# A change to a kernel

A Trainium2 kernel in raw Bass. Each change is traced through the code before it is run; then its result is given, and at the end why.

## The inputs

From the reference program:

~~~python
D_MODEL = 1024
BATCH = 1
SEQ = 1024
DEPTH = 1
N_META = 16
GRID_W = 64
HEAD_DIM = 64
N_Q_HEADS = 8
N_KV_HEADS = 2
GQA_GROUP = N_Q_HEADS // N_KV_HEADS
ATTN_WIDTH = N_Q_HEADS * HEAD_DIM
KV_WIDTH = N_KV_HEADS * HEAD_DIM
FOURIER_GROUPS = 8
FOURIER_GROUP_DIM = 64
FOURIER_WIDTH = FOURIER_GROUPS * FOURIER_GROUP_DIM
MIX_WIDTH = FOURIER_WIDTH + ATTN_WIDTH
IN_WIDTH = 2 * FOURIER_WIDTH + ATTN_WIDTH + 2 * KV_WIDTH + ATTN_WIDTH
SPLIT_POINTS = (FOURIER_WIDTH, 2 * FOURIER_WIDTH, 2 * FOURIER_WIDTH + ATTN_WIDTH,
                2 * FOURIER_WIDTH + ATTN_WIDTH + KV_WIDTH,
                2 * FOURIER_WIDTH + ATTN_WIDTH + 2 * KV_WIDTH)
Q_BLOCK = 128
ROPE_THETA = 10000.0
AXIS_ROT_DIM = HEAD_DIM // 2
AXIS_N_FREQ = AXIS_ROT_DIM // 2
EPS = 1e-6
ATT_HEADS = 8
ATT_WIDTH = ATT_HEADS * HEAD_DIM
CONV_GROUPS = 8
CONV_WIDTH = D_MODEL - ATT_WIDTH
CONV_K = 3
FFN_CONV_K = 3
D_FF = 2816
RMS_EPS = 1e-6
_drawn_inputs = setup_inputs
def setup_inputs(seed=0):
    out = dict(first_inputs(seed))
    for name, value in second_inputs(seed + 1).items():
        if name != "x":
            out[name + "_2"] = value
    return out
def setup_inputs(seed=0):
    import zlib
    import numpy as np
    out = dict(_drawn_inputs(seed))
    spreads = {}
    factors = {'b_fmix': 4.271, 'q_norm_g': 8.0, 'k_norm_g': 8.0}
    for name, (base, spread) in spreads.items():
        noise = np.random.default_rng([zlib.crc32(name.encode()), seed]).standard_normal(out[name].shape)
        drawn = base * np.exp(spread * noise) if base else spread * noise
        out[name] = __import__('jax').numpy.asarray(drawn.astype(out[name].dtype))
    for name, factor in factors.items():
        out[name] = (out[name] * factor).astype(out[name].dtype)
    return out
~~~

## The kernel

This version passes the check below. Parts that the changes do not touch are left out, as marked.

~~~python
from contextlib import ExitStack
import concourse.bass as bass
import numpy as np
from concourse import mybir
F32 = mybir.dt.float32
F32R = mybir.dt.float32r
ALU = mybir.AluOpType
ACT = mybir.ActivationFunctionType
AX = mybir.AxisListType.X
P = 128
D = 1024
KT = D // P
N_TOK = 1024
TT = N_TOK // P
META = 16
POS = N_TOK + META
EPS = 1e-6
DH = 64
HEADS = 8
KV_HEADS = 2
GROUP = HEADS // KV_HEADS
FW = 512
# ... lines 23 to 28 left out
WCH = 1024
KEYS = 1044
KPART = KEYS // 3
KTILES = 9
FF = 2816
FT = FF // P
PAIR = 2 * P
# ... lines 36 to 41 stand in the diff
A_GATE_PAIRS = (2, 3, 2, 3)
GATE1 = 1792
STEPS = HEADS * TT
GATES = [(kind, f) for f in range(KT) for kind in ("ga", "gc")]
# ... lines 46 to 61 left out
C_AGATE = C_Q + 4
C_OUT = C_AGATE + 4
C_V2 = C_OUT + 8
# ... lines 65 to 75 left out
T_KV = T_DFT + 32
T_Q = T_KV + KTILES
T_OUT = T_Q + TT
# ... lines 79 to 111 left out
        first = 2 * TT * s - 1 if s else 0
# ... lines 113 to 148 left out
def tm_signals():
# ... lines 150 to 152 left out
    groups += [(KTILES, C_KV + 2), (TT, C_Q + 4), (TT, C_OUT + 4), (TT, C_OUT + 8), (TT, C_V2 + 4),
               (TT, C_OUT2 + 4), (TT, C_OUT2 + 8)]
    out, count = [], 0
    for units, used in groups:
        for u in range(units):
            if used is not None and u == units - 1:
                out.append(("w_used", used))
# ... lines 160 to 162 left out
    return out
SEMS = """
x_in0 x_in1 x_in2 x_in3 x_in4 x_in5 x_in6 x_in7 x_in8
zero_set w_staged0 w_staged1 w_hi w_split w_used tm_mm tm_free fm_free nt_in0 nt_in1 nt_xn nt_mm nt_hi nt_free
# ... lines 167 to 174 stand in the diff
gl_in0 gl_in1 gl_sig br_mm mg_free mg_t mr_hi mr_done
gains2_in xr_in0 xr_in1 x2_out x2_stored
dn_mm up_half up_c up_s up_g up_f dn_hi dn_lo dn_ya dn_yv gains3_in xf_in0 xf_in1 f_out f_stored
""".split()
def two_block_kernel(nc, a, const, scratch, out):
    ctx = ExitStack()
    with ctx:
        S = {name: ctx.enter_context(nc.semaphore(name)) for name in SEMS}
        TM = tm_signals()
        base = (nc.sbuf_base + 63) // 64 * 64
        def at(name, shape, first, dt=F32):
# ... lines 186 to 189 left out
        WS = at("w_staging", [P, 2, SLOT], 0)
# ... lines 191 to 194 left out
        SS = at("sumsq", [P, 16], c0 + 288)
        LN = at("ln", [P, 16], c0 + 304)
        YY = at("rsqrt_guess", [P, 16], c0 + 320)
        MM = at("mean", [P, 16], c0 + 336)
        YA = at("newton_a", [P, 16], c0 + 352)
        YB = at("newton_b", [P, 16], c0 + 368)
# ... lines 201 to 213 left out
        for block_uses, first in (((N_U, N_A1), R2 + 10240), ((N_A2, N_A4), R2 + 8192)):
# ... lines 215 to 243 left out
        KV = at("k_v", [P, KTILES, PAIR], R2 + 5632)
# ... lines 245 to 247 left out
        VV = at("v_hi_ones_lo", [P, KTILES, KV_HEADS, 3 * DH], R2 + 12368, F32R)
# ... lines 249 to 256 left out
        AG = at("a_gate", [P, 2, FW], T0 + 2088)
        RC = at("row_sum_inv", [DH, FW], T0 + 3112)
        OT = at("attended", [P, 4, PAIR], T0 + 3624)
        PT = at("probs_t", [P, 2, KTILES, 4 * P], R1, F32R)
        MIXA = at("mixed_a", [P, 2, 4, N_TOK], R1 + 9216, F32R)
# ... lines 262 to 277 left out
        AT = at("att_out", [P, 2, PAIR], B + 21504)
# ... lines 279 to 302 left out
        JUNK3 = at("junk3", [P, D], R1 + 11264)
        PB = ctx.enter_context(nc.psum_tensor("psum", [P, 8, 512], F32))
        def pair(d):
            return PB[:, 2 * d:2 * d + 2, :].rearrange("p b n -> p (b n)")
# ... lines 307 to 313 stand in the diff
            return WR[:, c % 4, 0, :], WR[:, c % 4, 1, :]
        def plain(r):
            return r.bitcast(F32)
        def tokens_of(u):
            return (META + P * u, P) if u < TT else (0, META)
        def pair_place(p):
            r = DH * (p // 4 % 2)
            return slice(r, r + DH), slice(PAIR * (p % 4), PAIR * (p % 4) + PAIR), p % 4
        def turned(i):
            return sum(stick_tile(x) // 4 + 1 for x in range(i))
        def down_ready(eng, half, t):
            if t < 3:
                eng.wait_ge(S["dn_mm"], 3 * half + t + 1)
            else:
                eng.wait_ge(S["w_used"], C_DOWN + FT * (half + 1))
# ... lines 329 to 339 left out
        def mix_ready(eng, u, h):
            if h:
                eng.wait_ge(S["w_used"], C_MIX + u + 1)
# ... lines 343 to 374 left out
        def _(sp):
# ... lines 376 to 380 left out
            for n, c in enumerate(ORDER):
                if c == 2:
                    small_loads(sp)
                if c == C_BR:
                    sp.wait_ge(S["vh_set"], HEADS)
                    sp.wait_ge(S["vh_hi"], HEADS)
                    for b in range(2):
                        sp.wait_ge(S[f"at_st{b}"], 16 * (PAIRS // 4 * 3 // 2))
                    for f in range(3):
                        sp.dma_start(ATR[:, f, :], scratch["att"][P * f:P * f + P, :]).then_inc(S["as_in"], 16)
                if c == C_BR + 1:
                    sp.wait_ge(S["z_mm"], STEPS)
# ... lines 393 to 402 left out
                for first, src in parts:
                    size = int(np.prod(src.shape[1:]))
                    dst = WS[:, n % 2, first:first + size]
                    if len(src.shape) == 3:
                        dst = dst.rearrange("p (k n) -> p k n", k=src.shape[1])
                    sp.dma_start(dst, src).then_inc(S[f"w_staged{n % 2}"], 16)
            with sp.Fori(1, FT) as j:
                for s in range(2):
                    sp.wait_ge(S["w_split"], j * 2 + (C_UP + s - 1))
                    sp.dma_start(WS[:, s, 0:WCH].rearrange("p (k n) -> p k n", k=KT),
                                 up[:, :, bass.ds(j * P + s * FF, P)]).then_inc(S[f"w_staged{s}"], 16)
            down = a["w_down_2"][0].rearrange("(k p) n -> p k n", p=P)
            for half in range(2):
                with sp.Fori(0, FT // 2) as j:
                    for s in range(2):
                        sp.wait_ge(S["w_split"], j * 2 + (C_DOWN + FT * half + s - 1))
                        sp.dma_start(WS[:, s, 0:WCH].rearrange("p (k n) -> p k n", k=1),
                                     down[:, bass.ds(j * 2 + s, 1), :]).then_inc(S[f"w_staged{s}"], 16)
        @block.gpsimd
        def _(pool):
            def split(c, s, hi, lo, width, staged, free):
                pool.wait_ge(S[f"w_staged{s}"], staged)
                if free is not None:
                    pool.wait_ge(S["w_used"], free)
                w = width - 8
                pool.tensor_tensor(hi[:, w:width], WS[:, s, w:width], ZERO[:, :], ALU.add)
                pool.tensor_scalar(hi[:, 0:w], WS[:, s, 0:w], 1.0, 0.0, ALU.mult, ALU.add).then_inc(S["w_hi"], 1)
                pool.wait_ge(S["w_hi"], c + 1)
                pool.tensor_tensor(lo[:, 0:width], WS[:, s, 0:width], plain(hi[:, 0:width]),
                                   ALU.subtract).then_inc(S["w_split"], 1)
# ... lines 433 to 438 left out
                split(c, c % 2, *slot(c), w_dram[c][0], staged[c % 2], c - 3 if c >= 4 else None)
            pool.wait_ge(S["nt_mm"], N_A1 + KTILES)
            pool.memset(plain(VV[:, TT, :, :]), 0.0).then_inc(S["vv_set"], 1)
# ... lines 442 to 447 stand in the diff
                    with pool.Fori(0, whole // 4) as i:
                        for k in range(4):
                            c = c_from + k
                            split(i * 4 + c, c % 2, *slot(c), WCH,
                                  i * (32 * parts) + (staged[c % 2] + 16 * parts * (k // 2 + 1)), i * 4 + (c - 3))
                    for x in range(2):
                        staged[x] += 8 * parts * whole
                for c in range(c_from + whole, c_to):
# ... lines 456 to 474 stand in the diff
                c = ORDER[n] if n < len(ORDER) else n
                staged[n % 2] += 16
                if c == C_UP + 2:
                    pool.wait_ge(S["nt_xn"], N_A4 + TT)
                if c in (C_UP, C_UP + 1):
                    split(n, n % 2, SIDE[:, c - C_UP, 0, :], SIDE[:, c - C_UP, 1, :], WCH, staged[n % 2], C_OUT2)
                else:
                    split(n, n % 2, *slot(c), WCH, staged[n % 2], c - 3)
            run(C_UP + 4, C_END, 1)
        @block.tensor
        def _(pe):
# ... lines 486 to 490 left out
            def three(dst, sh, sl, mh, ml, first, last):
                pe.matmul(dst, sh, mh, start=first, stop=False)
                pe.matmul(dst, sh, ml, start=False, stop=False)
                return pe.matmul(dst, sl, mh, start=False, stop=last)
# ... lines 495 to 502 left out
            def tm_units(t0, units, c0, chunks, ncols, stat, before=None, after=None, follows=False, lead=1):
                def part(u, j):
                    n, ins = t0 + u, None
                    if j == 0:
                        if before is not None:
                            before(u)
                        if u >= 4 or follows:
                            pe.wait_ge(S["tm_free"], n - 3)
                    if u == 0:
                        pe.wait_ge(S["w_split"], turn_of(c0 + j) + 1)
                    mh, ml = slot(c0 + j)
                    for q in range(WCH // ncols):
                        k = j * (WCH // ncols) + q
                        sh, sl = stat(u, k)
                        ins = three(PB[0:sh.shape[1], tm_bank(n), 0:ncols], sh, sl, mh[:, q * ncols:(q + 1) * ncols],
                                    ml[:, q * ncols:(q + 1) * ncols], k == 0, k == KT - 1)
                    if u == units - 1:
                        ins.then_inc(S["w_used"], 1)
                    elif j == chunks - 1:
                        ins.then_inc(S["tm_mm"], 1)
                for j in range(chunks):
                    for u in range(lead):
                        part(u, j)
                if after is not None:
                    for u in range(lead):
                        after(u)
                for u in range(lead, units - 2):
                    for j in range(chunks):
                        part(u, j)
                    if after is not None:
                        after(u)
                for j in range(chunks):
                    part(units - 2, j)
                    part(units - 1, j)
                if after is not None:
                    after(units - 2)
                    after(units - 1)
            def fm_unit(c, mov, banks, between=None, halves=range(2)):
                pe.wait_ge(S["w_split"], c + 1)
                sh, sl = slot(c)
                for h in halves:
                    for k in range(KT):
# ... lines 545 to 547 left out
                        if h == 1 and k == KT - 1:
                            ins.then_inc(S["w_used"], 1)
# ... lines 550 to 600 left out
            def kv_unit(u):
# ... lines 602 to 605 left out
                for j in range(2):
# ... lines 607 to 613 left out
                    if u == KTILES - 1:
                        ins.then_inc(S["w_used"], 1)
                    elif j:
                        ins.then_inc(S["tm_mm"], 1)
            def turn_k(u):
                rows = tokens_of(u)[1]
                pe.wait_ge(S["pr_rope"], u + 1)
                if u >= 2:
                    pe.wait_ge(S["kv_kll"], 2 * (u - 1))
                for g in range(KV_HEADS):
                    ins = pe.transpose(turned_k(u)[:, g, 0:rows], KRQ[0:rows, u % 2, DH * g:DH * g + DH], IDENT[0:rows, 0:rows])
                ins.then_inc(S["pr_t"], 1)
            def turn_q(u):
                pe.wait_ge(S["pr_rope"], KTILES + u + 1)
                if u >= 2:
                    pe.wait_ge(S["pr_done"], u - 1)
                elif u == 0:
                    pe.wait_ge(S["kv_kll"], 2 * KTILES)
# ... lines 632 to 636 left out
                ins.then_inc(S["pr_t"], 1)
# ... lines 638 to 657 left out
            settle(tm=T_Q + TT - 2)
            fm_unit(C_AGATE, a1_half, A_GATE_PAIRS[0])
            turn_q(TT - 2)
            settle(tm=T_Q + TT)
# ... lines 662 to 665 left out
            def scores(i):
                h, t = divmod(i, TT)
                for b in range(3):
                    if i:
                        pe.wait_ge(S["sc_exp"], 3 * i - 2 + b)
# ... lines 671 to 673 left out
                ins.then_inc(S["sc_mm"], 1)
            def turn_probs(i):
                pe.wait_ge(S["sc_exp"], 3 * i + 3)
                for g in range(3):
                    if i:
                        pe.wait_ge(S["pt_lo"], 3 * (i - 1) + g + 1)
                    for kt in range(4 * g, min(4 * g + 4, KTILES)):
                        first, rows = tokens_of(kt)
                        ins = pe.transpose(PB[0:rows, 3 + g, P * (kt % 4):P * (kt % 4) + P],
                                           PR[:, i % 2, first:first + rows], IDENT[:, :])
                    ins.then_inc(S["pt_mm"], 1)
            def attend(p, part):
                g = p // 4 // GROUP
                if part == 0:
                    pe.wait_ge(S["pt_lo"], 6 * (p + 1))
# ... lines 689 to 701 stand in the diff
            settle(fm=U_AGATE + 2)
            fm_unit(C_AGATE + 3, a1_half, A_GATE_PAIRS[3], halves=range(1))
            scores(1)
            settle(fm=U_AGATE + 3)
            turn_probs(0)
            fm_unit(C_AGATE + 3, a1_half, A_GATE_PAIRS[3], halves=range(1, 2))
            for i in range(2, HEADS * TT + 3):
                if i < HEADS * TT:
                    scores(i)
                if i <= HEADS * TT:
                    turn_probs(i - 1)
                if i == 3:
# ... lines 714 to 728 stand in the diff
                return (A2[:, x, k, P * u:P * u + P] for x in range(2))
            def a2_half(k, h):
                return (A2[:, x, k, FW * h:FW * (h + 1)] for x in range(2))
            tm_units(T_V2, TT, C_V2, 4, FW, a2_stat, follows=True,
                     before=lambda u: pe.wait_ge(S["nt_free"], N_A2 + u + 1),
# ... lines 734 to 736 left out
            def mix(count):
                nonlocal at_unit, at_matmul
                for _ in range(count):
# ... lines 740 to 750 left out
                    if m == UNIT // 2 - 1:
                        ins.then_inc(S["w_used" if h else "mix_half"], 1)
# ... lines 753 to 755 left out
            def stick_scores(i):
# ... lines 757 to 764 left out
                for b in range((n + FW - 1) // FW):
                    lo, hi = FW * b, min(n, FW * (b + 1))
# ... lines 767 to 911 left out
        def _(act):
            chain = [0]
            jobs = [0, 0]
            def mark(ins):
                chain[0] += 1
                ins.then_inc(S["a_chain"], 1)
                return chain[0]
# ... lines 919 to 950 left out
            def u_out(t):
                first, rows = tokens_of(t)
                act.wait_ge(S["nt_mm"], t + 1)
                act.activation(UT[:, :, first:first + rows], pair_tiles(t % 2)[:, :, 0:rows],
                               ACT.Copy).then_inc(S["nt_free"], 1)
# ... lines 956 to 969 left out
            for j in range(2 * KT):
# ... lines 971 to 973 left out
                act.activation(AF[:, 0, k, FOLDS * h:FOLDS * h + n], FSUM[:, j % 2, 0:n], ACT.Copy).then_inc(S["fold_hi"], 1)
            act.wait_ge(S["cw_mm"], 1)
            for i in range(2):
                act.activation(CW[:, 0, i, :, :], PB[:, i, :].rearrange("p (j n) -> p j n", j=4),
                               ACT.Copy).then_inc(S["cw_hi"], 1)
            act.wait_ge(S["tail_in"], 16)
            act.activation(TAIL[:, 0, :, :], TAILR[:, :, :], ACT.Copy).then_inc(S["tail_hi"], 1)
            act.wait_ge(S["fpad"], 1)
            for u in range(2 * NF):
                h, _, rows = folded(u)
                ready(T_FIN + u)
                act.activation(FC[0:rows, 0, h, u % NF, :], PB[0:rows, tm_bank(T_FIN + u), :],
                               ACT.Copy).then_inc(S["tm_hi"], 1)
            for h in range(2):
                for m in range(8):
# ... lines 989 to 992 left out
                    act.activation(DE[:, 0, m // 4, m % 4, :], PB[:, tm_bank(n), 0:HALF], ACT.Copy).then_inc(S["tm_hi"], 1)
                if h:
                    act.wait_ge(S["w_used"], C_DFT + 4)
# ... lines 996 to 1004 left out
            def kv_copy(u):
                rows = tokens_of(u)[1]
                ready(T_KV + u)
                act.activation(KV[0:rows, u, :], PB[0:rows, tm_bank(T_KV + u), 0:PAIR], ACT.Copy).then_inc(S["tm_free"], 1)
            def k_square(u):
                rows = tokens_of(u)[1]
                act.wait_ge(S["tm_free"], T_KV + u + 1)
                act.activation(KSQ[0:rows, u % 2, 0:P], KV[0:rows, u, 0:P], ACT.Square).then_inc(S["pr_sq"], 1)
            def k_guess(u):
                guess(tokens_of(u)[1], 8 * (u % 2), KV_HEADS, 1.0 / DH, True)
            act.wait_ge(S["tm_free"], T_KV)
            for t in range(KTILES):
# ... lines 1017 to 1021 left out
                act.activation(A1[:, 0, :, first:first + rows], pair_tiles(n % 2)[:, :, 0:rows],
                               ACT.Copy).then_inc(S["nt_hi"], 1)
                if t:
                    kv_copy(t - 1)
                if t in (4, 6):
                    k_square(t // 2 - 2)
# ... lines 1028 to 1034 stand in the diff
                    if u >= 2:
# ... lines 1036 to 1041 stand in the diff
                    first, rows = tokens_of(u - 1)
                    act.wait_ge(S["pr_t"], u)
                    for x in range(2):
                        act.activation(KHH[DH * x:DH * x + DH, :, first:first + rows],
                                       turned_k(u - 1)[:, :, 0:rows], ACT.Copy).then_inc(S["kv_khh"], 1)
            for f in range(4):
                act.wait_ge(S["w_used"], C_FGATE + f + 1)
# ... lines 1049 to 1057 left out
            def q_hi(u):
                act.wait_ge(S["pr_t"], KTILES + u + 1)
                act.activation(QS[0:DH, :, P * u:P * u + P], pair_tiles(u % 2)[0:DH, :, :], ACT.Copy).then_inc(S["pr_hi"], 1)
            for u in range(TT + 1):
                if u < TT:
                    n = T_Q + u
                    ready(n)
                    act.activation(SQ[:, (KTILES + u) % 2, :], PB[:, tm_bank(n), :], ACT.Square).then_inc(S["pr_sq"], 1)
# ... lines 1066 to 1070 left out
            def a_gate(f):
                act.wait_ge(S["w_used"], C_AGATE + f + 1)
# ... lines 1073 to 1086 left out
            def load_a_gate(b):
                h, c = divmod(b, 2)
                r = DH * (h % 2)
                act.dma_start(AG[r:r + DH, b % 2, :], scratch["a_gate"][DH * h:DH * h + DH, FW * c:FW * c + FW])\
                   .then_inc(S[f"ag_in{b % 2}"], 16)
            def probs_hi(i, groups=range(3)):
                t = i % 4
                if t % 2 == 0 and i >= 4:
                    act.wait_ge(S["av_mm"], i // 2 - 1)
                for g in groups:
                    n = 3 * i + g
                    act.wait_ge(S["pt_mm"], n + 1)
                    rows = P if g < 2 else META
                    kts = slice(4 * g, min(4 * g + 4, KTILES))
                    act.activation(PT[0:rows, 0, kts, P * t:P * t + P],
                                   PB[0:rows, 3 + g, 0:P * (4 if g < 2 else 1)].rearrange("p (k n) -> p k n", n=P),
                                   ACT.Copy).then_inc(S["pt_hi"], 1)
            def row_sum_inv(p):
                act.wait_ge(S["av_mm"], p + 1)
                if p >= 2:
                    act.wait_ge(S["o_bank"], p - 1)
                rc = RC[:, PAIR * (p % 2):PAIR * (p % 2) + PAIR]
                link(act.activation(rc, PB[DH:P, 6 + p % 2, 0:PAIR], ACT.Ln))
                act.activation(rc, rc, ACT.Exp, scale=-1.0).then_inc(S["o_inv"], 1)
            def attended_hi(p):
                row, col, buf = pair_place(p)
                act.wait_ge(S["o_out"], p + 1)
                act.activation(MIXA[row, 0, p // 8, col], OT[row, buf, :], ACT.Copy).then_inc(S["o_hi"], 1)
                if p % 2 and p // 2 + 2 < 2 * HEADS:
                    load_a_gate(p // 2 + 2)
            for i in range(HEADS * TT):
                if i == 2:
                    act.wait_ge(S["pt_zero"], 1)
# ... lines 1120 to 1130 left out
                act.wait_ge(S["sc_max"], i + 1)
                for b in range(3):
                    act.activation(PR[:, i % 2, KPART * b:KPART * (b + 1)], PB[:, b, 0:KPART], ACT.Exp,
                                   bias=NB[:, i % 2:i % 2 + 1], scale=-1.0).then_inc(S["sc_exp"], 1)
                if i >= 2:
                    probs_hi(i - 1, range(2, 3))
                if i >= 5 and i % 2:
                    row_sum_inv((i - 5) // 2)
                if i >= 8 and i % 2 == 0:
                    attended_hi((i - 8) // 2)
                if i == HEADS * TT // 2 + 2:
                    act.dma_start(MFR[:, :, :], scratch["mixed_f"].rearrange("(k p) n -> p k n", p=P)).then_inc(S["mf_in"], 16)
            probs_hi(HEADS * TT - 1)
# ... lines 1144 to 1155 stand in the diff
                c, u = divmod(m, TT)
                act.dma_start(XR[:, m % 2, :], a["x"][0, P * u:P * u + P, FW * c:FW * c + FW]).then_inc(S[f"op_in{m % 2}"], 16)
            load_residual(0)
            load_residual(1)
            for m in range(2, TT + 2):
                act.wait_ge(S["tm_free"], T_OUT + m - 1)
                load_residual(m)
            def hi_of_tile(n, dst, t):
                act.wait_ge(S["nt_mm"], n + 1)
                act.activation(dst[:, 0, :, P * t:P * t + P], pair_tiles(n % 2), ACT.Copy).then_inc(S["nt_hi"], 1)
            load_tables()
            for s in range(TT + LAG):
                if s < TT:
                    act.wait_ge(S["tm_free"], T_OUT + TT + s + 1)
# ... lines 1170 to 1181 left out
            for u in range(TT):
                n = T_V2 + u
                ready(n)
                act.activation(VR[:, u, :], PB[:, tm_bank(n), :], ACT.Copy).then_inc(S["tm_free"], 1)
            act.wait_ge(S["causal_in"], 16)
            act.activation(CAUSAL[:, :], CAUSALR[:, :], ACT.Copy).then_inc(S["causal_set"], 1)
            act.activation(IDR[:, :], IDENT[:, :], ACT.Copy).then_inc(S["causal_set"], 1)
            act.wait_ge(S["x1_stored"], 16 * TT)
            act.wait_ge(S["nt_free"], N_A4)
            def stack_hi(u, h):
                kind, cols = MIX[u][0], slice(FW * h, FW * h + FW)
                mix_ready(act, u, h)
                for x in range(2):
# ... lines 1195 to 1198 left out
                    else:
                        for q in (r, DH - r):
                            act.activation(KHH2[x][q:q + DH, cols], mix_bank(h)[r:r + DH, :],
                                           ACT.Copy).then_inc(S["st_a"], 1)
            def values_hi(pair_of_heads, x):
# ... lines 1204 to 1206 left out
                act.activation(VH[:, :, x, 0, :], VR[:, :, first:first + DH], ACT.Copy).then_inc(S["vh_hi"], 1)
# ... lines 1208 to 1222 left out
            def weights_hi(i, g):
# ... lines 1224 to 1231 left out
                act.activation(WT[:, 0, 4 * g:4 * g + w, P * (t % 2):P * (t % 2) + P],
                               PB[:, 4, 0:P * w].rearrange("p (k n) -> p k n", n=P), ACT.Copy).then_inc(S["wt_hi"], 1)
# ... lines 1234 to 1260 left out
            def store_attended(p):
                row = slice(DH * (p // 4 % 2), DH * (p // 4 % 2) + DH)
                first, col = DH * (p // 4), P * (stick_tile(2 * p) // 2 * 2)
# ... lines 1264 to 1432 left out
        def _(v):
            chain = [0]
            jobs = [0]
            def mark(ins):
                chain[0] += 1
                ins.then_inc(S["v_chain"], 1)
                return chain[0]
            def link(ins):
                v.wait_ge(S["v_chain"], mark(ins))
            def refine(rows, col, n, scale, dst, step=1):
                jobs[0] += 1
                ss, m, y, ya, yb, dst = (b[0:rows, col:col + step * (n - 1) + 1:step] for b in (SS, MM, YY, YA, YB, dst))
# ... lines 1445 to 1514 left out
            for u in range(2 * NF):
                h, _, rows = folded(u)
                v.wait_ge(S["tm_hi"], u + 1)
                v.tensor_tensor(FC[0:rows, 1, h, u % NF, :], PB[0:rows, tm_bank(T_FIN + u), :],
                                plain(FC[0:rows, 0, h, u % NF, :]), ALU.subtract).then_inc(S["tm_free"], 1)
# ... lines 1520 to 1523 left out
            for h in range(2):
                for m in range(8):
                    n = T_DFT + 16 * h + m
                    v.wait_ge(S["tm_hi"], 2 * NF + 8 * h + m + 1)
                    v.tensor_tensor(DE[:, 1, m // 4, m % 4, :], PB[:, tm_bank(n), 0:HALF],
                                    plain(DE[:, 0, m // 4, m % 4, :]), ALU.subtract).then_inc(S["tm_free"], 1)
                skip = META - 1 if h == 0 else 0
                drop = 0 if h == 0 else 1
                for j in range(4):
# ... lines 1533 to 1536 left out
                    v.tensor_tensor(FT1[:, j, k0 + skip - META:k0 + HALF - META], CHA[:, j % 2, skip:HALF],
                                    PB[:, tm_bank(n + 1), skip:HALF], ALU.subtract).then_inc(S["tm_free"], 1)
                    last = POS - k0 - META
                    v.tensor_tensor(FT1[:, j, last:last - (HALF - drop):-1], CHA[:, j % 2, 0:HALF - drop],
                                    PB[:, tm_bank(n + 1), 0:HALF - drop], ALU.add).then_inc(S["tm_free"], 1)
                    if h and j % 2:
                        again(j // 2, P)
            def rotate(m, square, rows, nh):
                w, col = nh * DH, 8 * (m % 2)
                heads = lambda b: b.rearrange("p (g d) -> p g d", d=DH)
                v.wait_ge(S["pr_sq"], m + 1)
                v.reduce_sum(SS[0:rows, col:col + nh], heads(square[0:rows, m % 2, 0:w]), AX).then_inc(S["rs_ss"], 1)
            def rotate_rest(n, m, q, t, rows, nh, src, YN, YC, YS, RQ):
                w, col = nh * DH, 8 * (m % 2)
# ... lines 1551 to 1553 left out
                ins = v.tensor_tensor(heads(YN[0:rows, 0:w]), heads(src[0:rows, 0:w]),
                                      RSTD[0:rows, col:col + nh].unsqueeze(2).broadcast_to([rows, nh, DH]), ALU.mult)
# ... lines 1556 to 1560 left out
                mark(v.tensor_tensor(heads(YC[0:rows, 0:w]), heads(YN[0:rows, 0:w]),
                                     ROPE[0:rows, 2 * q, t, :].unsqueeze(1).broadcast_to([rows, nh, DH]), ALU.mult))
                link(v.tensor_tensor(pairs(YS[0:rows, 0:w]), pairs(YN[0:rows, 0:w])[:, :, :, ::-1],
                                     ROPE[0:rows, 2 * q + 1, t, :].rearrange("p (f e) -> p f e", e=2).unsqueeze(1)
                                     .broadcast_to([rows, nh, DH // 2, 2]), ALU.mult))
                if m >= 2:
                    v.wait_ge(S["pr_t"], m - 1)
                v.tensor_tensor(RQ[0:rows, m % 2, 0:w], YC[0:rows, 0:w], YS[0:rows, 0:w], ALU.add).then_inc(S["pr_rope"], 1)
            def k_rotate(u):
                rotate_rest(T_KV + u, u, 1, u, tokens_of(u)[1], KV_HEADS, KV[:, u, :], KYN, KYC, KYS, KRQ)
            for t in range(KTILES + 1):
# ... lines 1572 to 1576 left out
                if t in (5, 7):
                    rotate(t // 2 - 2, KSQ, P, KV_HEADS)
                elif t in (6, 8):
                    k_rotate(t // 2 - 3)
            for u in range(KTILES + 1):
                if u < KTILES:
                    rows = tokens_of(u)[1]
# ... lines 1584 to 1590 stand in the diff
                        k_rotate(u)
                if u:
                    first, rows = tokens_of(u - 1)
                    v.wait_ge(S["kv_khh"], 2 * u)
                    for x in range(2):
                        v.tensor_tensor(KLL[DH * x:DH * x + DH, :, first:first + rows],
                                        turned_k(u - 1)[:, :, 0:rows],
                                        plain(KHH[0:DH, :, first:first + rows]), ALU.subtract).then_inc(S["kv_kll"], 1)
            v.wait_ge(S["kv_kll"], 2 * KTILES)
            for b in (KHH, KLL):
                v.tensor_copy(b[:, :, POS:KEYS], plain(b[:, :, 0:KEYS - POS])).then_inc(S["kdup"], 1)
            for f in range(4):
                e = GE[:, f % 2, :]
                v.wait_ge(S["gate_sig"], f + 1)
                v.tensor_tensor(e, pair(F_GATE_PAIRS[f]), e, ALU.mult).then_inc(S["fm_free"], 1)
                v.wait_ge(S["fm_free"], f + 1)
                v.tensor_tensor(FT1[:, f, :], FT1[:, f, :], e, ALU.mult).then_inc(S["gate_out"], 1)
            v.wait_ge(S["gate_stored"], 48)
            def q_lo(u):
                cols = slice(P * u, P * u + P)
                v.wait_ge(S["pr_hi"], u + 1)
                v.tensor_tensor(QS[DH:P, :, cols], pair_tiles(u % 2)[0:DH, :, :], plain(QS[0:DH, :, cols]),
                                ALU.subtract).then_inc(S["pr_done"], 1)
            for u in range(TT + 1):
                if u < TT:
                    rotate(KTILES + u, SQ, P, HEADS)
                    rotate_rest(T_Q + u, KTILES + u, 0, u, P, HEADS, PB[:, tm_bank(T_Q + u), :], YN, YC, YS, RQ)
                if 0 < u < TT:
                    q_lo(u - 1)
            def a_gate(f):
                e = GE2[:, f % 2, :]
                v.wait_ge(S["gate_sig"], 4 + f + 1)
                v.tensor_tensor(e, pair(A_GATE_PAIRS[f]), e, ALU.mult).then_inc(S["fm_free"], 1)
                v.wait_ge(S["fm_free"], 4 + f + 1)
                v.tensor_scalar(e, e, 1.0, None, ALU.mult).then_inc(S["gate_out"], 1)
# ... lines 1626 to 1628 left out
            a_gate(2)
            def probs_lo(i, groups=range(3)):
                t = i % 4
                for g in groups:
# ... lines 1633 to 1639 stand in the diff
                row, col, buf = pair_place(p)
                v.wait_ge(S["o_inv"], p + 1)
                if p == 0:
                    v.wait_ge(S["gate_stored"], 112)
                if p >= 4:
                    v.wait_ge(S["o_lo"], p - 3)
                v.tensor_tensor(OT[row, buf, :], PB[0:DH, 6 + p % 2, 0:PAIR],
                                RC[:, PAIR * (p % 2):PAIR * (p % 2) + PAIR], ALU.mult).then_inc(S["o_bank"], 1)
            for i in range(HEADS * TT):
# ... lines 1649 to 1658 stand in the diff
                    probs_lo(i - 1, range(2))
                if i >= 6 and i % 2 == 0:
                    attended((i - 6) // 2)
                if i:
                    probs_lo(i - 1, range(2, 3))
# ... lines 1664 to 1673 stand in the diff
                ready(T_OUT + m)
                v.wait_ge(S[f"op_in{m % 2}"], 16 * (m // 2 + 1))
                v.tensor_tensor(H[:, u, FW * c:FW * c + FW], PB[:, tm_bank(T_OUT + m), :], XR[:, m % 2, :],
                                ALU.add).then_inc(S["tm_free"], 1)
# ... lines 1678 to 1680 left out
            for s in range(TT + LAG):
# ... lines 1682 to 1689 left out
                if s < TT:
                    v.scalar_tensor_tensor(out=H[:, s, :], in0=H[:, s, :], scalar=RX[:, s:s + 1], in1=GF[:, :],
                                           op0=ALU.mult, op1=ALU.mult).then_inc(S["x1_out"], 1)
            def values_lo(pair_of_heads, x):
                first = P * pair_of_heads + DH * x
                v.wait_ge(S["vh_hi"], 2 * pair_of_heads + x + 1)
                v.tensor_tensor(VH[:, :, x, 1, :], VR[:, :, first:first + DH], plain(VH[:, :, x, 0, :]),
                                ALU.subtract).then_inc(S["vh_set"], 1)
            def stack_lo(u, h):
                kind, n = MIX[u]
                cols = slice(FW * h, FW * h + FW)
                v.wait_ge(S["st_a"], 12 * n + (2 * (h + 1) if kind == "q" else 4 + 4 * (h + 1)))
                for x in range(2):
                    r = DH * x
                    if kind == "q":
                        v.scalar_tensor_tensor(out=QS2[x][DH - r:P - r, cols], in0=mix_bank(h)[r:r + DH, :],
                                               scalar=DH ** -0.5, in1=plain(QS2[x][r:r + DH, cols]),
                                               op0=ALU.mult, op1=ALU.subtract).then_inc(S["st_v"], 1)
                    else:
                        for q in (r, DH - r):
                            v.tensor_tensor(KLL2[x][q:q + DH, cols], mix_bank(h)[r:r + DH, :],
                                            plain(KHH2[x][r:r + DH, cols]), ALU.subtract).then_inc(S["st_v"], 1)
            def exponent(i):
# ... lines 1713 to 1720 left out
                v.tensor_tensor(s, z, l, ALU.subtract).then_inc(S["z_e"], 1)
            def weights_lo(i, g):
# ... lines 1723 to 1729 left out
                v.tensor_tensor(WT[:, 1, 4 * g:4 * g + w, cols], PB[:, 4, 0:P * w].rearrange("p (k n) -> p k n", n=P),
                                plain(WT[:, 0, 4 * g:4 * g + w, cols]), ALU.subtract).then_inc(S["wt_lo"], 1)
            def attended2(p):
                row = slice(DH * (p // 4 % 2), DH * (p // 4 % 2) + DH)
# ... lines 1734 to 1736 left out
                v.tensor_copy(AT[row, p % 2, :], PB[0:DH, 5, 0:PAIR]).then_inc(S["at_hi"], 1)
                v.wait_ge(S["at_hi"], p + 1)
                v.tensor_tensor(AT[row, p % 2, :], PB[DH:P, 5, 0:PAIR], AT[row, p % 2, :], ALU.add).then_inc(S["at_out"], 1)
# ... lines 1740 to 1803 left out
            for f in range(KT):
                v.wait_ge(S["gl_sig"], f + 1)
                v.wait_ge(S["br_mm"], f + 1)
                v.tensor_tensor(MT[:, 1, :], pair(branch_pair(f, 0)), GLD[:, f % 2, 1, :], ALU.mult).then_inc(S["mg_free"], 1)
                v.wait_ge(S["w_used"], C_BR + f + 1)
                if f:
                    v.wait_ge(S["mr_done"], f)
                v.tensor_tensor(MT[:, 0, :], pair(branch_pair(f, 1)), GLD[:, f % 2, 0, :], ALU.mult).then_inc(S["mg_free"], 1)
                v.wait_ge(S["mg_free"], 2 * f + 2)
                v.tensor_tensor(MT[:, 0, :], MT[:, 0, :], MT[:, 1, :], ALU.add).then_inc(S["mg_t"], 1)
                v.wait_ge(S["mr_hi"], f + 1)
                v.tensor_tensor(MR[:, 1, f, :], MT[:, 0, :], plain(MR[:, 0, f, :]), ALU.subtract).then_inc(S["mr_done"], 1)
            v.wait_ge(S["gains2_in"], 32)
            for s in range(TT + LAG):
                refine_pair(s)
                if s < TT:
# ... lines 1820 to 1822 left out
                    v.tensor_tensor(Y[:, s, :], Y[:, s, :], XRR[:, s % 2, :], ALU.add).then_inc(S["x2_out"], 1)
# ... lines 1824 to 1829 left out
            def up_steps(i, last):
                for s in range(4):
# ... lines 1832 to 1838 left out
                    v.scalar_tensor_tensor(out=UB[:, g, 1:N_TOK], in0=up[:, 0:N_TOK - 1], scalar=w1,
                                           in1=UB[:, g, 1:N_TOK], op0=ALU.mult, op1=ALU.add).then_inc(S["up_s"], 1)
                    v.wait_ge(S["up_s"], i * 4 + (s + 1))
                    v.scalar_tensor_tensor(out=UB[:, g, 2:N_TOK], in0=up[:, 0:N_TOK - 2], scalar=w0,
                                           in1=UB[:, g, 2:N_TOK], op0=ALU.mult, op1=ALU.add).then_inc(S["fm_free"], 1)
                    if g:
                        v.wait_ge(S["up_g"], i * 2 + (q + 1))
                        v.tensor_tensor(FFT[:, bass.ds(i * 2 + q, 1), :].rearrange("p a n -> p (a n)"), UB[:, 0, :],
                                        UB[:, 1, :], ALU.mult).then_inc(S["up_f"], 1)
            def mid_lo(half, j, s):
# ... lines 1849 to 1851 left out
                v.tensor_tensor(FS[:, s, 1, :], src, plain(FS[:, s, 0, :]), ALU.subtract).then_inc(S["dn_lo"], 1)
# ... lines 1853 to 1855 left out
            def finish(half, s):
                m = 4 * half + s
                refine(P, s, 1, 1.0 / D, RSTD)
                link(v.scalar_tensor_tensor(out=Y2[:, s, :], in0=Y2[:, s, :], scalar=RSTD[:, s:s + 1],
                                            in1=GL[:, :], op0=ALU.mult, op1=ALU.mult))
                v.wait_ge(S[f"xf_in{m % 2}"], 16 * (m // 2 + 1))
                v.tensor_tensor(Y2[:, s, :], Y2[:, s, :], XF[:, m % 2, :], ALU.add).then_inc(S["f_out"], 1)
# ... lines 1863 to 1878 left out
                for t in range(4):
                    down_ready(v, half, t)
                    v.tensor_copy(Y2[:, t, FW:D], PB[:, 2 * t + 1, :]).then_inc(S["dn_yv"], 1)
            for s in range(4):
# ... lines 1883 to 1892 stand in the diff
    out = token_major(w1, 0, FW)
    out += [(SLOT, [(0, const["dft_main"][i])]) for i in range(4)]
    out += token_major(w1, 1536, 256)
# ... lines 1896 to 1902 stand in the diff
    branches = [a[k][0].rearrange("(k p) n -> p k n", p=P) for k in ("w_att_branch_2", "w_conv_branch_2")]
    out += [(WCH, [(FW * i, b[:, :, P * f:P * f + P]) for i, b in enumerate(branches)]) for f in range(KT)]
    out += token_major(a["w_out_2"][0], 0, FW) + token_major(a["w_out_2"][0], FW, FW)
    assert len(out) == C_UP
    return out
def constants():
# ... lines 1909 to 1913 left out
    row, col = j // grid - (N_TOK // grid) // 2, j % grid - grid // 2
    freqs = 1.0 / (10000.0 ** (np.arange(axis) * 2.0 / (2 * axis)))
    ang = np.concatenate([row[:, None] * freqs, col[:, None] * freqs], axis=-1)
# ... lines 1917 to 1925 left out
    for g in range(2):
        s = slice(DH * g, DH * g + DH)
# ... lines 1928 to 1962 left out
~~~

## The check

Each version is built for the chip and then run in the instruction-level simulator with its race detector on. The run must end, and the outputs must be finite and agree with the reference within bounds. A version can fail by a data race, a semaphore race, a deadlock, NaN or inf, wrong values, a read of memory that it has not written, or a refusal by the build. The simulator fills memory that was never written with NaN and refuses most reads of bytes that still belong to an earlier tile. The race detector takes semaphore waits and drains, with what follows from them, as order. Queue order serves between TensorE's matmuls and transposes, except in the row-tile case below; on another engine it does not order a compute instruction's write after an earlier compute instruction's read, whatever the distance. It also counts as data races, when nothing orders them, two engines on one PSUM bank and 32-partition quadrant, reads included; two matmuls from different row tiles of one tiling mode into one bank and quadrant; and two Pool instructions in which different Q7 cores both read or both write the same 16 partitions, the cores being counted from each operand's start partition. A wait on an engine's compute instruction covers its earlier compute instructions. Most reads of SBUF or PSUM bytes last written under another tensor's name are refused, padding included.

## Change 1, to the kernel above

~~~diff
--- before.py
+++ after.py
@@ -36,6 +36,10 @@
 PAIRS = HEADS * TT // 2
 NEG = -2.0 ** 100
 LAG = 3
+META_VLO = 32
+META_LO = 64
+META_ROWS = 80
+MIX_ORDER = (4, 5, 0, 1, 2, 3, 6, 7)
 VROWS = FT * 2 + 4 + 4
 EXP_AND_LN = 6
 F_GATE_PAIRS = (1, 2, 3, 1)
@@ -167,8 +171,8 @@
 v_chain a_chain rs_ss rs_y consts vec_zero vec_in vec_t vec_done rope_in cw_zero cw_in cw_mm cw_hi cw_done
 fold_sum fold_hi fold_done fpad tm_hi tail_in tail_hi tail_done ch_a ch_out
 gate_sig gate_out gate_stored f_gate_last vv_set
-pr_sq pr_rope pr_t pr_hi pr_done kv_khh kv_kll kv_vhi kdup
-sc_mm sc_max sc_exp pt_mm pt_zero pt_hi pt_lo av_mm ag_in0 ag_in1 o_inv o_bank o_out o_hi o_lo
+pr_sq pr_rope pr_t pr_hi pr_done kv_khh kv_kll kv_vhi vv_meta kdup
+sc_mm sc_max sc_exp pt_mm pt_zero pt_hi pt_lo pt_meta av_mm ag_in0 ag_in1 o_inv o_bank o_out o_hi o_lo
 mf_in mf_hi mf_done op_in0 op_in1 gains_in x1_out x1_stored
 causal_in causal_set st_a st_v z_mm z_l z_e z_w wt_mm wt_hi wt_lo av2_mm at_hi at_out ones_set vr_set vh_hi vh_set
 mix_half mix_a mix_v cv_pad cv_y cv_st at_st0 at_st1 g_st0 g_st1 ct_in ct_hi ct_done as_in as_hi as_done
@@ -307,7 +311,7 @@
         def pair_tiles(d):
             return PB[:, 2 * d:2 * d + 2, :].rearrange("p b (k n) -> p (b k) n", n=P)
         def tm_bank(n):
-            return 4 + (n + (T_Q <= n < T_OUT)) % 4
+            return 4 + (n + (n >= T_Q)) % 4
         def turned_k(u):
             return PB[0:DH, u % 2, 0:PAIR].rearrange("p (g n) -> p g n", n=P)
         def slot(c):
@@ -442,6 +446,8 @@
             pool.memset(plain(VV[:, 0:TT, :, DH:2 * DH]), 1.0).then_inc(S["vv_set"], 1)
             pool.wait_ge(S["vv_set"], 2)
             pool.memset(plain(VV[0:META, TT, :, DH:2 * DH]), 1.0).then_inc(S["vv_set"], 1)
+            pool.memset(plain(VV[META_LO:META_LO + META, TT, :, DH:2 * DH]), 1.0).then_inc(S["vv_set"], 1)
+            pool.wait_ge(S["vv_set"], 4)
             def run(c_from, c_to, parts):
                 whole = (c_to - c_from) // 4 * 4
                 if whole:
@@ -456,19 +462,42 @@
                     staged[c % 2] += 16 * parts
                     split(c, c % 2, *slot(c), WCH, staged[c % 2], c - 3)
             run(peeled, C_OUT + 4, 1)
-            for p in range(PAIRS + 1):
-                if p < PAIRS:
-                    row, _, buf = pair_place(p)
-                    b = p // 2
-                    pool.wait_ge(S["o_bank"], p + 1)
-                    pool.wait_ge(S[f"ag_in{b % 2}"], 16 * (b // 2 + 1))
-                    pool.tensor_tensor(OT[row, buf, :], OT[row, buf, :], AG[row, b % 2, PAIR * (p % 2):PAIR * (p % 2) + PAIR],
-                                       ALU.mult).then_inc(S["o_out"], 1)
-                if p:
-                    row, col, buf = pair_place(p - 1)
-                    pool.wait_ge(S["o_hi"], p)
-                    pool.tensor_tensor(MIXA[row, 1, (p - 1) // 8, col], OT[row, buf, :], plain(MIXA[row, 0, (p - 1) // 8, col]),
-                                       ALU.subtract).then_inc(S["o_lo"], 1)
+            def gated(p):
+                row, _, buf = pair_place(p)
+                b = p // 2
+                pool.wait_ge(S["o_bank"], p + 1)
+                pool.wait_ge(S[f"ag_in{b % 2}"], 16 * (b // 2 + 1))
+                pool.tensor_tensor(OT[row, buf, :], OT[row, buf, :], AG[row, b % 2, PAIR * (p % 2):PAIR * (p % 2) + PAIR],
+                                   ALU.mult).then_inc(S["o_out"], 1)
+            def gated_lo(p):
+                row, col, buf = pair_place(p)
+                pool.wait_ge(S["o_hi"], p + 1)
+                pool.tensor_tensor(MIXA[row, 1, p // 8, col], OT[row, buf, :], plain(MIXA[row, 0, p // 8, col]),
+                                   ALU.subtract).then_inc(S["o_lo"], 1)
+            pool.wait_ge(S["w_used"], C_OUT)
+            pool.memset(plain(PT[:, 0, TT, :]), 0.0).then_inc(S["pt_zero"], 1)
+            pool.wait_ge(S["pt_zero"], 1)
+            for i in range(STEPS):
+                t = slice(P * (i % 4), P * (i % 4) + P)
+                pool.wait_ge(S["pt_hi"], 3 * i + 3)
+                if i >= 7:
+                    pool.wait_ge(S["o_out"], (i - 7) // 2 + 1)
+                if i >= 10:
+                    pool.wait_ge(S["o_lo"], (i - 10) // 2 + 1)
+                pool.tensor_scalar(PT[META_VLO:META_VLO + META, 0, TT, t], plain(PT[0:META, 0, TT, t]), 1.0, 0.0,
+                                   ALU.mult, ALU.add).then_inc(S["pt_meta"], 1)
+                pool.wait_ge(S["pt_meta"], i + 1)
+                if i >= 6 and i % 2 == 0:
+                    gated((i - 6) // 2)
+                if i >= 9 and i % 2:
+                    gated_lo((i - 9) // 2)
+            gated(PAIRS - 3)
+            gated_lo(PAIRS - 4)
+            gated(PAIRS - 2)
+            gated_lo(PAIRS - 3)
+            gated(PAIRS - 1)
+            gated_lo(PAIRS - 2)
+            gated_lo(PAIRS - 1)
             run(C_OUT + 4, C_BR, 1)
             run(C_BR, C_OUT2, 2)
             for n in range(C_OUT2, C_UP + 4):
@@ -689,13 +718,18 @@
                     if p >= 2:
                         pe.wait_ge(S["o_bank"], p - 1)
                 dst = PB[:, 6 + p % 2, 0:PAIR]
-                for kt in (range(5), range(5, KTILES))[part]:
+                if part and p == 0:
+                    pe.wait_ge(S["vv_meta"], 1)
+                if part:
+                    pe.wait_ge(S["pt_meta"], 2 * p + 2)
+                for kt in (range(5), range(5, TT))[part]:
                     ph, pl = (PT[:, x, kt, PAIR * (p % 2):PAIR * (p % 2) + PAIR] for x in range(2))
                     pe.matmul(dst, VV[:, kt, g, 0:P], ph, start=kt == 0, stop=False)
                     pe.matmul(dst[0:DH, :], VV[:, kt, g, P:P + DH], ph, start=False, stop=False)
-                    ins = pe.matmul(dst, VV[:, kt, g, 0:P], pl, start=False, stop=kt == KTILES - 1)
+                    pe.matmul(dst, VV[:, kt, g, 0:P], pl, start=False, stop=False)
                 if part:
-                    ins.then_inc(S["av_mm"], 1)
+                    pe.matmul(dst, VV[0:META_ROWS, TT, g, 0:P], PT[0:META_ROWS, 0, TT, PAIR * (p % 2):PAIR * (p % 2) + PAIR],
+                              start=False, stop=True).then_inc(S["av_mm"], 1)
             pe.wait_ge(S["kdup"], 2)
             pe.wait_ge(S["pr_done"], TT)
             scores(0)
@@ -714,15 +748,16 @@
                     settle(fm=U_AGATE + 4)
                 if i >= 3:
                     attend((i - 3) // 2, (i - 3) % 2)
-            pe.wait_ge(S["o_bank"], PAIRS)
-            def mix_stat(u, k):
+            def mix_stat(u, j):
+                k = MIX_ORDER[j]
                 if u == 0 and k < 4:
                     pe.wait_ge(S["mf_done"], k + 1)
-                elif u == 0 and k == 4:
-                    pe.wait_ge(S["o_lo"], PAIRS)
+                elif u == 0:
+                    pe.wait_ge(S["o_lo"], PAIRS // 4 * (k - 3))
                 m = MIXF if k < 4 else MIXA
                 return (m[:, x, k % 4, P * u:P * u + P] for x in range(2))
-            tm_units(T_OUT, TT, C_OUT, 4, FW, mix_stat, lead=2)
+            tm_units(T_OUT, TT, C_OUT, 4, FW, mix_stat, lead=2,
+                     before=lambda u: pe.wait_ge(S["o_bank"], PAIRS - 3 + u) if 2 <= u < 4 else None)
             tm_units(T_OUT + TT, TT, C_OUT + 4, 4, FW, mix_stat, follows=True, lead=2,
                      after=lambda u: transpose_tile(N_A2 + u - LAG, N_A2, N_A2) if u >= LAG else None)
             def a2_stat(u, k):
@@ -1028,7 +1063,7 @@
                 elif t in (5, 7):
                     k_guess(t // 2 - 2)
             kv_copy(KTILES - 1)
-            act.wait_ge(S["vv_set"], 3)
+            act.wait_ge(S["vv_set"], 4)
             for u in range(KTILES + 1):
                 if u < KTILES:
                     rows = tokens_of(u)[1]
@@ -1036,6 +1071,10 @@
                         k_square(u)
                     act.activation(VV[0:rows, u, :, 0:DH], KV[0:rows, u, P:2 * P].rearrange("p (g d) -> p g d", g=KV_HEADS),
                                    ACT.Copy).then_inc(S["kv_vhi"], 1)
+                    if u == TT:
+                        act.activation(VV[META_LO:META_LO + META, TT, :, 0:DH],
+                                       KV[0:META, TT, P:2 * P].rearrange("p (g d) -> p g d", g=KV_HEADS),
+                                       ACT.Copy).then_inc(S["vv_meta"], 1)
                     if u >= 2:
                         k_guess(u)
                 if u:
@@ -1144,12 +1183,14 @@
             row_sum_inv(PAIRS - 2)
             attended_hi(PAIRS - 4)
             attended_hi(PAIRS - 3)
-            row_sum_inv(PAIRS - 1)
             act.wait_ge(S["mf_in"], 16)
+            act.wait_ge(S["av_mm"], PAIRS)
             for f in range(4):
-                if f >= 2:
-                    attended_hi(PAIRS - 4 + f)
                 act.activation(MIXF[:, 0, f, :], MFR[:, f, :], ACT.Copy).then_inc(S["mf_hi"], 1)
+                if f == 0:
+                    row_sum_inv(PAIRS - 1)
+                if f in (1, 2):
+                    attended_hi(PAIRS - 3 + f)
             act.dma_start(GF[:, :], a["final_g"].partition_broadcast(P)).then_inc(S["gains_in"], 16)
             act.dma_start(GB[N_A2][:, :], a["norm_mix_pre_2"][0, :].partition_broadcast(P)).then_inc(S["gains_in"], 16)
             def load_residual(m):
@@ -1584,7 +1625,8 @@
                     if u >= 2:
                         rotate(u, KSQ, rows, KV_HEADS)
                     v.wait_ge(S["kv_vhi"], u + 1)
-                    mark(v.tensor_tensor(VV[0:rows, u, :, 2 * DH:3 * DH],
+                    v_lo = VV[0:rows, u, :, 2 * DH:3 * DH] if u < TT else VV[META_VLO:META_VLO + META, TT, :, 0:DH]
+                    mark(v.tensor_tensor(v_lo,
                                          KV[0:rows, u, P:2 * P].rearrange("p (g d) -> p g d", g=KV_HEADS),
                                          plain(VV[0:rows, u, :, 0:DH]), ALU.subtract))
                     if u >= 2:
@@ -1633,7 +1675,8 @@
                     rows = P if g < 2 else META
                     kts = slice(4 * g, min(4 * g + 4, KTILES))
                     v.wait_ge(S["pt_hi"], 3 * i + g + 1)
-                    v.tensor_tensor(PT[0:rows, 1, kts, P * t:P * t + P],
+                    lo = PT[:, 1, kts, P * t:P * t + P] if g < 2 else PT[META_LO:META_ROWS, 0, kts, P * t:P * t + P]
+                    v.tensor_tensor(lo,
                                     PB[0:rows, 3 + g, 0:P * (4 if g < 2 else 1)].rearrange("p (k n) -> p k n", n=P),
                                     plain(PT[0:rows, 0, kts, P * t:P * t + P]), ALU.subtract).then_inc(S["pt_lo"], 1)
             def attended(p):
@@ -1649,10 +1692,6 @@
                 v.wait_ge(S["sc_mm"], i + 1)
                 v.tensor_reduce(NB[:, i % 2:i % 2 + 1], PB[:, 0:3, 0:KPART], mybir.AxisListType.XY,
                                 ALU.min).then_inc(S["sc_max"], 1)
-                if i == 1:
-                    v.wait_ge(S["w_used"], C_OUT)
-                    v.memset(plain(PT[:, :, KTILES - 1, :]), 0.0).then_inc(S["pt_zero"], 1)
-                    v.wait_ge(S["pt_zero"], 1)
                 if i == 3:
                     a_gate(3)
                 if i:
@@ -1664,10 +1703,11 @@
             probs_lo(HEADS * TT - 1)
             attended(PAIRS - 3)
             attended(PAIRS - 2)
-            attended(PAIRS - 1)
             for f in range(4):
                 v.wait_ge(S["mf_hi"], f + 1)
                 v.tensor_tensor(MIXF[:, 1, f, :], MFR[:, f, :], plain(MIXF[:, 0, f, :]), ALU.subtract).then_inc(S["mf_done"], 1)
+                if f == 0:
+                    attended(PAIRS - 1)
             v.wait_ge(S["mf_done"], 4)
             def residual(m):
                 c, u = divmod(m, TT)
@@ -1883,10 +1923,10 @@
                 finish(1, s)
 N_CONSTS = 2
 def weight_chunks(a, const):
-    def token_major(w, first, n):
+    def token_major(w, first, n, order=None):
         per = WCH // n
         v = w.rearrange("(k p) n -> p k n", p=P)
-        return [(WCH, [(0, v[:, per * j:per * j + per, first:first + n])]) for j in range(KT // per)]
+        return [(WCH, [(0, v[:, per * j:per * j + per, first:first + n])]) for j in order or range(KT // per)]
     def feature_tile(w, first):
         return (WCH, [(0, w.rearrange("(k p) n -> p k n", p=P)[:, :, first:first + P])])
     w1, w2 = a["w_in"][0], a["w_in_2"][0]
@@ -1896,7 +1936,8 @@
     out += [feature_tile(w1, FW + P * f) for f in range(4)]
     out += token_major(w1, 1024, FW)
     out += [feature_tile(w1, GATE1 + P * f) for f in range(4)]
-    out += token_major(a["w_out"][0], 0, FW) + token_major(a["w_out"][0], FW, FW)
+    halves = [k // 2 for k in MIX_ORDER[::2]]
+    out += token_major(a["w_out"][0], 0, FW, halves) + token_major(a["w_out"][0], FW, FW, halves)
     out += token_major(w2, 1024, FW)
     first = {"q": 0, "k": 512, "cb": 1536, "cc": 2048, "cx": 2560, "ga": 3072, "gc": 4096}
     out += [feature_tile(w2, first[kind] + P * f) for kind, f in MIX]
~~~

### Trace

1. Hunks in order.
 - Constants: META_VLO 32, META_LO 64, META_ROWS 80, and MIX_ORDER.
 - Semaphores `vv_meta` and `pt_meta` are added.
 - `tm_bank`: the +1 shift now holds for every n from T_Q on.
 - Pool: ones go to VV rows 64-79 of tile 8, with a wait for `vv_set` 4.
 - Pool: the pair loop becomes a STEPS loop with the PT memset, a copy of PT rows 0-15 to 32-47, and `gated`/`gated_lo`.
 - PE `attend`: the meta tile becomes one K=80 matmul.
 - PE output projection: order MIX_ORDER, finer `o_lo` waits, `o_bank` waits only at units 2 and 3.
 - ACT: wait `vv_set` 4, second v_hi copy to rows 64-79, reordered tail.
 - DVE: v_lo for the meta tile goes to rows 32-47 of columns 0:DH, probs lo to PT rows 64-79 of plane 0, memset removed, `attended(31)` moved.
 - Weight chunks of `w_out` are permuted.

2. Arithmetic of the meta tile. VV rows 0-15 hold v_hi|ones, rows 32-47 hold v_lo|zero, rows 64-79 hold v_hi|ones. PT holds hi, hi, lo in the same rows. Columns 0:DH give vhi·ph + vlo·ph + vhi·pl, and the sum columns give ph + pl. These are the three old products and the same row sum. Rows 16-31 and 48-63 are zeroed in VV by `memset(plain(VV[:, TT, :, :]), 0.0)` and in PT by `PT[:, 0, TT, :]`, both under their own names.

3. Who writes VV before PE reads it? The zero memset is waited (`vv_set` 2) before the ones. ACT waits 4 before v_hi, so both v_hi copies follow. DVE v_lo waits `kv_vhi` 9 and so follows too. PE waits `kdup` and `pr_done`, later DVE marks that cover v_lo, and `vv_meta` 1 before `attend(0, 1)`. Shapes are [16,2,64] on both sides. Closed.

4. Does the moved PT memset deadlock? Pool has just split chunk C_OUT+3, whose `free` is c-3 = C_OUT, so `w_used` C_OUT is already met. PE reaches that increment after `scores(1)` and `turn_probs(0)`, which need `sc_exp` 3 but nothing later from Pool. ACT waits `pt_zero` at i = 2. DVE at i = 1 waits `pt_hi` 1 in `probs_lo(0)`. ACT's `probs_hi(0)` call lies in left-out lines. DVE needed it before the max of step 2 in the old code as well, and the only new link, `pt_zero`, comes from Pool, which waits on neither of the two. Every ACT write to PT follows `pt_zero`, if placed after the i == 2 wait, and DVE's follow `pt_hi`. DVE's lost `w_used` wait is inherited through that chain.

5. PT slots. Step i uses slot i%4. For i = 0 Pool waits `pt_hi` 3, copies, and `pt_meta` becomes 1. `attend(0, 1)` waits `pt_meta` 2, and lo comes through `pt_lo` 6 in part 0. For i = 20 ACT waits `av_mm` 9, so pair 8 (steps 16, 17) has been consumed; that matmul waited `pt_meta` 18, so Pool's read of rows 0-15 is over as well. Pool's write to rows 32-47 follows `pt_hi` 63 and with it `av_mm` 9. DVE's rows 64-79 follow likewise. For i = 63, `pt_meta` 64 serves pair 31. Closed.

6. Can Q7 cores clash? The copy writes partitions 32-47 with core 0, while `gated` on row 0 touches them with core 2. Copy then gated: `wait_ge(pt_meta, i + 1)` stands between. Gated then the next copy: at i = 7 the wait is `o_out` 1, and gated(0) ran at i = 6; at i = 9 it is 2 for gated(1). Gated_lo then copy: at i = 10 `o_lo` 1 for gated_lo(0) from i = 9; at i = 62 `o_lo` 27 for gated_lo(26) from i = 61. The memset is separated by `pt_zero` 1, which also covers earlier splits. `gated` and `gated_lo` start at partition 0 or 64, and equal partitions always meet equal cores. After the loop the first split waits `w_used` C_OUT+1, which comes after unit 0 waited `o_lo` 32. The Trainium skill warns that consecutive Pool instructions are no barrier; the waits here supply it.

7. Progress in the main loop. Pool `gated(p)` sits at i = 2p+6 behind `pt_hi` of step 2p+6, made by ACT by i = 2p+7. ACT needs `o_out` p+1 at i = 2p+8. `gated_lo(p)` at 2p+9 needs `pt_hi` from ACT by i = 2p+10, after `attended_hi(p)`. DVE `attended(p)` at 2p+6 needs `o_lo` p-3, from Pool i = 2p+1. PE part 1 of pair p at i = 2p+4 needs Pool i = 2p+1, whose preceding `gated(p-3)` needs DVE i = 2p. No link points forward.

8. Tail. The loop ends with gated(28) and gated_lo(27). Afterwards the order is gated 29, lo 28, gated 30, lo 29, gated 31, lo 30, lo 31: all 32, once each. ACT runs `attended_hi` 28 and 29, waits `av_mm` 32, then f0, `row_sum_inv(31)`, f1, hi(30), f2, hi(31), f3. DVE runs attended 29, 30, then mf f0, attended(31). `attended(31)` needs `o_inv` 32 after ACT's f0, and `row_sum_inv(31)` needs `o_bank` 30. There is no cycle. The explicit `av_mm` wait replaces the one lost before MIXF is written. The later XR and GF loads still follow `o_out` 32.

9. PSUM banks at T_OUT. Units 2 and 3 wait `o_bank` 31 and 32, that is pair 30 in bank 6 and pair 31 in bank 7. This fits only if T_OUT+1 is 0 mod 4. T_OUT = T_DFT+32+9+8, so T_DFT must be 2 mod 4. Its definition is left out; 1040 tokens folded into about 521 rows give NF = 5 and ten FIN units, which agrees. Then units 0 and 1 use banks 4 and 5, last used by `turn_probs(63)`. `attend(31, 0)` waited `pt_lo` 192, and DVE's lo follows ACT's hi, so both readers are finished. Unit 4 waits `tm_free` T_OUT+1 and reuses bank 4.

10. Does the lasting shift hurt later phases? Within T_OUT to T_V2 all units shift alike and `follows=True` keeps n-3. Where other users of banks 4-7 enter (mix, branches, T_OUT2), the waits are in left-out lines. V2's last unit moves from bank 6 to 7, and T_OUT2's first from 7 to 4. Nothing printed shows a conflict.

11. Order of contraction. MIX_ORDER[::2] = 4, 0, 2, 6 gives halves 2, 0, 1, 3, so chunk 0 carries k 4, 5, then 0, 1, then 2, 3, then 6, 7. `mix_stat` maps j the same way, and start/stop stay on j = 0 and 7. The `o_lo` waits are 8, 16, 24, 32 for k = 4..7, matching `p // 8`. Unit 1 follows unit 0 in each lead chunk. Closed.

12. Legality. K = 80 from partition 0, output in one bank. Starts are at 0, 32, 64 with 16 rows. Pool touches SBUF only. DVE's lo reads one PSUM and one SBUF operand. Each F32R output is written as existing ones are. The semaphore list stays below the 256 on the core, of which some are reserved.

13. Weighing. No fault was found in the printed lines. The riskiest new access is Pool's cross-partition write to PT rows 32-47; it is closed by `wait_ge(pt_meta, i + 1)` and the `o_out`/`o_lo` waits before each copy. What remains is the unseen bank handover after the `tm_bank` change. The forecast is a pass.

Verdict before the run: it passes the check (chance of passing: 82 in 100).

### Result

The version passed the check. It also gave the right result on a Trainium2 chip.

## Why change 1 passed

A near version failed with a data race:

~~~text
RaceCondition: Serialization hazard (Pool instruction with Q7 core 2 writing SBUF partitions 32-47 then Pool instruction with Q7 core 0 writing SBUF partitions 32-47): the earlier instruction is Pool instruction #97 and engine Pool is only synchronized with Pool instructions through #96 when the current instruction issues; two Q7 cores both reading, or both writing, the same 16 SBUF partitions at the same time can corrupt data and hang the Pool engine (seen on trn2 hardware). Make the Pool engine wait for the earlier instruction's completion before it issues the current one.
Earlier instruction:
[cut]
~~~

From that version to this one:

~~~diff
--- before.py
+++ after.py
@@ -481,4 +481,8 @@
                 t = slice(P * (i % 4), P * (i % 4) + P)
                 pool.wait_ge(S["pt_hi"], 3 * i + 3)
+                if i >= 7:
+                    pool.wait_ge(S["o_out"], (i - 7) // 2 + 1)
+                if i >= 10:
+                    pool.wait_ge(S["o_lo"], (i - 10) // 2 + 1)
                 pool.tensor_scalar(PT[META_VLO:META_VLO + META, 0, TT, t], plain(PT[0:META, 0, TT, t]), 1.0, 0.0,
                                    ALU.mult, ALU.add).then_inc(S["pt_meta"], 1)
~~~

The easiest place to break is Pool's new copy into `PT[META_VLO:META_VLO + META, 0, TT, t]`. Its operand starts at partition 32, so Q7 core 0 writes partitions 32-47. `gated` and `gated_lo` with the row slice 0-63 start at 0, so core 2 writes those same partitions. The rule comes from the message: two cores both writing the same 16 partitions need the earlier instruction complete before Pool issues the later one, by a Pool wait or an explicit drain between the instructions, whatever tensors they belong to. The Trainium skill's GPSIMD reference likewise says that consecutive Pool instructions are no barrier between cores.

Copy to helper is ordered by `pool.wait_ge(S["pt_meta"], i + 1)`, which both versions have. The near version lacked the reverse direction. Its message reports core 2 first, then core 0, with Pool synchronized only through #96 and #97 still open. The pair is likely `gated(0)` from i = 6 and the copy of i = 7, though the message names neither.

The added `o_out` wait asks for 1 at i = 7, and the `o_lo` wait asks for 1 at i = 10, after `gated_lo(0)` at i = 9. At i = 62 they ask for 28 and 27, which cover `gated(27)` and `gated_lo(26)`. These are Pool's own earlier increments, so no cycle arises. The chip run of this version gave the right result; the near version on a chip: not run.

The trace in hindsight. The forecast was right. Step 6 decided it: it placed core 0 against core 2 on partitions 32-47 and closed both directions with the `pt_meta`, `o_out` and `o_lo` waits, the last two being exactly what the near version lacked.

Step 6 left out the new ones memset starting at 64, where core 0 writes 64-79; `pool.wait_ge(S["vv_set"], 4)` orders it before later splits. Step 9 rested on a guess for T_DFT (NF = 5), step 10 on left-out bank handovers, and step 4 on the unseen place of `probs_hi(0)`. The passing run settles that the checker finds no conflict or deadlock there.

To carry over. When a Pool instruction is added whose operand starts at another partition than its neighbours' operands, work out which Q7 core touches each 16 partitions, and look for a completion wait both after it and before it, on every loop trip.
